# A change to a kernel

A Trainium2 kernel in raw Bass. Each change is traced through the code before it is run; then its result is given, and at the end why.

## The inputs

From the reference program:

~~~python
D_MODEL = 1024
BATCH = 1
SEQ = 256
DEPTH = 2
M_HEADS = 4
M_QK_DIM = 128
M_V_DIM = 256
M_QK_WIDTH = M_HEADS * M_QK_DIM
M_V_WIDTH = M_HEADS * M_V_DIM
M_CHUNK = 64
CONV_K = 4
A_Q_HEADS = 16
A_KV_HEADS = 4
A_HEAD_DIM = 64
A_GROUP = A_Q_HEADS // A_KV_HEADS
A_Q_WIDTH = A_Q_HEADS * A_HEAD_DIM
A_KV_WIDTH = A_KV_HEADS * A_HEAD_DIM
WINDOW = 128
N_BUCKETS = 32
MAX_DISTANCE = 128
D_FF = 4 * D_MODEL
EPS = 1e-6
IN_SIZES = (2 * M_QK_WIDTH, M_V_WIDTH, M_V_WIDTH, M_HEADS, M_HEADS,
            A_Q_WIDTH, A_KV_WIDTH, A_KV_WIDTH, D_MODEL, D_MODEL)
N_IN = sum(IN_SIZES)
DEPTH_2 = 1
HEAD_DIM = 64
N_HEADS_MOBA = 8
N_HEADS_SB = 8
W_MOBA = N_HEADS_MOBA * HEAD_DIM
W_SB = N_HEADS_SB * HEAD_DIM
MOBA_BLOCK = 256
MOBA_TOPK = 3
Q_CHUNK = 128
PEER_HEADS = 8
PEER_NKEYS = 128
PEER_N_EXPERTS = PEER_NKEYS * PEER_NKEYS
PEER_QDIM = 256
PEER_HALF = PEER_QDIM // 2
PEER_TOPK = 16
PEER_TOK_CHUNK = 128
RMS_EPS = 1e-6
IN_WIDTH = sum(IN_SPLITS)
_drawn_inputs = setup_inputs
def setup_inputs(seed=0):
    out = dict(first_inputs(seed))
    for name, value in second_inputs(seed + 1).items():
        if name != "x":
            out[name + "_2"] = value
    return out
def setup_inputs(seed=0):
    import zlib
    import numpy as np
    out = dict(_drawn_inputs(seed))
    spreads = {}
    factors = {'conv_b': 3.53,
     'b_igate': 64.0,
     'attn_sinks': 3.911,
     'norm1_g_2': 3.935,
     'norm2_g_2': 17.102,
     'final_norm_g_2': 27.971}
    for name, (base, spread) in spreads.items():
        noise = np.random.default_rng([zlib.crc32(name.encode()), seed]).standard_normal(out[name].shape)
        drawn = base * np.exp(spread * noise) if base else spread * noise
        out[name] = __import__('jax').numpy.asarray(drawn.astype(out[name].dtype))
    for name, factor in factors.items():
        out[name] = (out[name] * factor).astype(out[name].dtype)
    return out
~~~

## The kernel

This version passes the check below. Parts that the changes do not touch are left out, as marked.

~~~python
from contextlib import ExitStack, contextmanager
import numpy as np
import concourse.bass as bass
from concourse import mybir
F32 = mybir.dt.float32
F32R = mybir.dt.float32r
U32 = mybir.dt.uint32
I32 = mybir.dt.int32
ALU = mybir.AluOpType
ACT = mybir.ActivationFunctionType
X = mybir.AxisListType.X
P = 128
D, SEQ, DEPTH = 1024, 256, 2
TT = SEQ // P
KT = D // P
# ... lines 16 to 18 left out
M_HEADS, M_DK, M_DV = 4, 128, 256
# ... lines 20 to 28 left out
P_HEADS, P_KEYS, P_TOP = 8, 128, 16
HP = 2 * P_HEADS
SLOTS = P_HEADS * P_TOP
N_EXPERTS = P_KEYS * P_KEYS
RING = 3
RAW_RING = 3
UNIT = 2048
GATE_F = 64
ALL_HEADS = TT * P_HEADS
ITEMS = TT * SLOTS
# ... lines 39 to 42 left out
def route_after(g):
    first = {1: 3, 2: 14, 3: 24}.get(g, P_TOP * (g - 2) + 4)
# ... lines 45 to 47 left out
def ring_places():
    places = []
    for n in range(ITEMS):
        last = {p: m for m, p in enumerate(places)}
        places.append(min((p for p in range(PLACES) if OPEN_FROM[p] <= n), key=lambda p: (last.get(p, -1), p)))
    return places
PLACE = ring_places()
USER_BEFORE = [max((m for m in range(n) if PLACE[m] == PLACE[n]), default=None) for n in range(ITEMS)]
USES_BEFORE = [PLACE[:n].count(PLACE[n]) for n in range(ITEMS)]
SIGNALS = {
# ... lines 58 to 63 stand in the diff
    "hn_ready": "a tile is normed", "turned": "a tile of features is transposed, in PSUM",
    "x_hi": "its rounded part is made", "x_lo": "and the rest of it",
    "gate_loaded": "the gates' weights are here", "gate_hi": "their rounded part", "gate_lo": "and the rest",
    "gate_done": "their product", "gate_in": "with its bias", "gate_nabs": "minus |forget gate|", "gate_exp": "its exp",
    "gate_ln": "log(1 + exp)", "gate_row": "a step of the running sums", "gate_m": "the last one: -(B + M)",
    "gate_enm": "exp(-(B + M))", "columns_done": "a, -M and exp(-m) stand on columns, in PSUM", "acol_ready": "and in memory",
    "pads_ready": "ones beside the values, zeros before the first token", "conv_tap": "a tap of the convolution",
    "conv": "its last tap", "silu_sig": "the sigmoid of it", "silu": "its silu", "z_ready": "a - M of a head",
# ... lines 72 to 85 left out
    "g_loaded": "a norm's weights are here", "x_fin": "the first block's output", "x_gain": "half a tile ahead of its norm, times the norm's weights",
# ... lines 87 to 194 left out
SLOT = [g % RING for g in range(QUERY0 + 2)] + [(QUERY0 + h % 2) % RING for h in range(2, P_HEADS)]
USER = [max((v for v in range(g) if SLOT[v] == SLOT[g]), default=None) for g in range(len(SLOT))]
HOME = [g % RING for g in range(QUERY0 + 5)] + [RAW_RING + i for i in range(3)]
LAST_AT_HOME = [max((v for v in range(g) if HOME[v] == HOME[g]), default=None) for g in range(len(HOME))]
class Counts:
# ... lines 200 to 204 left out
    def mark(self, name, key=0, by=1):
        assert (name, self.scope, key) not in self.where, (name, key)
        self.total[name] = self.total.get(name, 0) + by
        self.where[name, self.scope, key] = self.total[name]
        return by
    def at(self, name, key=0, scope=None):
        return self.known.where[name, self.scope if scope is None else scope, key] if self.known else 1
    @contextmanager
    def within(self, scope):
        outer, self.scope = self.scope, scope
        yield
        self.scope = outer
    def unit(self, u):
        return DEPTH * NU + u if self.scope == "second" else self.scope * NU + u
def build(nc, A, out, known):
    counts = Counts(known)
    ctx = ExitStack()
    at, mark = counts.at, counts.mark
    S = {name: ctx.enter_context(nc.semaphore(name)) for name in SIGNALS}
    with ctx:
# ... lines 225 to 230 left out
        xa_hi, xa_lo, xb_hi, xb_lo = xa[:, 0], xa[:, 1], xb[:, 0], xb[:, 1]
        w_hi, w_lo = sb("w_hi", [P, RING, UNIT], F32R), sb("w_lo", [P, RING, UNIT], F32R)
# ... lines 233 to 235 left out
        x_res = sb("x_res", [P, TT, D])
        ident = sb("ident", [P, P])
# ... lines 238 to 253 left out
        raw = [view(f"raw{s}", s * UNIT, UNIT) for s in range(RAW_RING)]
# ... lines 255 to 279 left out
        gb = view("gb", o, KT * SEQ).rearrange("p (k t) -> p k t", k=KT)
        sm = view("sm", o, 2 * 384).rearrange("p (b c) -> p b c", b=2)
        o += KT * SEQ
        aq = view("aq", o, KT * SEQ).rearrange("p (k t) -> p k t", k=KT)
# ... lines 284 to 290 left out
        att_banks = ctx.enter_context(nc.psum_tensor("att", [P, 4, 512], F32))
        att = [att_banks[:, b, :] for b in range(4)]
        units, units2 = layer_units(), second_units()
# ... lines 294 to 312 left out
        g_mlp, g_next = area("mo", 0, D), area("mo", D, D)
# ... lines 314 to 354 left out
        def unit_dma(sp, u):
            g = counts.unit(u)
            src = A["units2"][u * P:(u + 1) * P, :] if counts.scope == "second" else A["units"][counts.scope, u * P:(u + 1) * P, :]
            if LAST_AT_HOME[g] is not None:
                sp.wait_ge(S["lo_ready"], LAST_AT_HOME[g] + 1)
            s = HOME[g]
            sp.dma_start(raw[s], src).then_inc(S[f"w_loaded{s}"], mark(f"w_loaded{s}", u, 16))
        def sync_program(sp):
# ... lines 363 to 370 stand in the diff
                for u, unit in enumerate(units):
                    if unit == ("mqk", 2, "F"):
                        if l > 0:
                            sp.wait_ge(S["gate_lo"], at("gate_lo", 0, l - 1))
                        sp.dma_start(gate_raw[:], A["gates"][l].rearrange("p (k n) -> p k n", k=KT)).then_inc(
                            S["gate_loaded"], mark("gate_loaded", 0, 16))
                    elif unit == ("aq", 0, "F") and l == 0:
                        sp.dma_start(bias, A["bias"].rearrange("p (h c) -> p h c", h=A_HEADS)).then_inc(
                            S["bias_loaded"], mark("bias_loaded", 0, 16))
                    elif unit == ("wo", 0, "T"):
                        sp.wait_ge(S["turned"], at("turned", ("hm", KT - 1)))
                        sp.dma_start(g_mlp, rows_of(A["norm_mlp_g"][l:l + 1, :])).then_inc(S["g_loaded"], mark("g_loaded", "mlp", 16))
                        after = A["norm_mix_g"][l + 1:l + 2, :] if l + 1 < DEPTH else A["norm1_g_2"]
                        sp.dma_start(g_next, rows_of(after)).then_inc(S["g_loaded"], mark("g_loaded", "next", 16))
                    elif unit == ("up", 2, "F") and l == DEPTH - 1:
# ... lines 386 to 392 stand in the diff
                    sp.wait_ge(S["pair_done"], at("pair_done", STEPS[-1]))
                    sp.dma_start(g_peer, rows_of(A["norm2_g_2"])).then_inc(S["g_loaded"], mark("g_loaded", "n2", 16))
                    sp.dma_start(g_last, rows_of(A["final_norm_g_2"].rearrange("(o d) -> o d", o=1))).then_inc(
                        S["g_last_loaded"], mark("g_last_loaded", 0, 16))
                    sp.wait_ge(S["x_lo"], at("x_lo", ("y2", KT - 1)))
                    for h in range(HP):
                        sp.dma_start(raw_keys[:, h, :], A["peer_sub_keys_2"][0, h // 2, h % 2]).then_inc(
# ... lines 400 to 402 left out
            for h in (0, 1, 2, 5, 6, 7, 3, 4):
                if h == 5:
                    sp.wait_ge(S["pair_mx"], at("pair_mx", (PAIRS - 1, 1, 1)))
                elif h == 7:
                    sp.wait_ge(S["y_ready"], at("y_ready", 3))
                unit_dma(sp, at_unit2["pq", h])
            sp.wait_ge(S["final_ready"], at("final_ready"))
            sp.dma_start(out[0, 0:P, :], x_res[:, 0, :]).then_inc(S["out_stored"], 16)
            sp.wait_ge(S["half_ready"], at("half_ready"))
            sp.dma_start(out[0, P:2 * P, 0:512], x_res[:, 1, 0:512]).then_inc(S["out_stored"], 16)
            sp.wait_ge(S["out_stored"], 48)
        def split_hi(act, u):
            g = counts.unit(u)
            s = SLOT[g]
            if USER[g] is not None:
                act.wait_ge(S["unit_done"], USER[g] + 1)
            act.wait_ge(S[f"w_loaded{HOME[g]}"], at(f"w_loaded{HOME[g]}", u))
            nc.scalar.copy(w_hi[:, s, :], raw[HOME[g]]).then_inc(S["hi_ready"], 1)
        def split_lo(dve, u):
            g = counts.unit(u)
# ... lines 423 to 428 stand in the diff
            pool.wait_ge(S["hi_ready"], g + 1)
            pool.wait_ge(S["lo_ready"], g)
            nc.gpsimd.tensor_tensor(w_lo[:, s, :], raw[HOME[g]], w_hi[:, s, :].bitcast(F32), ALU.subtract).then_inc(S["lo_ready"], 1)
        def passes(out_, lh, ll, rh, rl, first, last):
            nc.tensor.matmul(out_, lh, rh, start=first, stop=False)
            nc.tensor.matmul(out_, ll, rh, start=False, stop=False)
            return nc.tensor.matmul(out_, lh, rl, start=False, stop=last)
        def unit_f(banks, s, xh, xl, key, turned=None, between=lambda: None):
# ... lines 437 to 446 left out
        def unit_wide(banks, s, x2, key, between=lambda: None):
# ... lines 448 to 456 left out
        def unit_y(banks, s, xh, xl, key, turned=None):
# ... lines 458 to 467 left out
        def unit_v(banks, s, xh, xl, key):
            h, lw = whi(s, "F"), wlo(s, "F")
            for t in range(TT):
                for k in range(8):
                    tok = slice(t * P, (t + 1) * P)
                    m = passes(banks[0][:, t * 256:(t + 1) * 256], xh[:, k, tok], xl[:, k, tok],
                               h[:, k, :], lw[:, k, :], k == 0, k == 7)
            m.then_inc(S["unit_done"], mark("unit_done", key))
        def half_t(banks, s, xh, xl, t, k0, first, last, ks=range(4)):
            h, lw = whi(s, "T"), wlo(s, "T")
            tok = slice(t * P, (t + 1) * P)
            for k in ks:
# ... lines 480 to 492 stand in the diff
                    if t == 0:
                        m.then_inc(S["tile_done"], mark("tile_done", (tag, n_)))
                    else:
                        m.then_inc(S["unit_done"], mark("unit_done", ("u", u)))
        def unit_t(banks, s, xh, xl, k0, first, last, key, between=lambda: None):
            for t in range(TT):
                if t == 1:
                    between()
                m = half_t(banks, s, xh, xl, t, k0, first, last)
            m.then_inc(S["unit_done"], mark("unit_done", key))
        ssq, rstd = small[:, 0:2], small[:, 2:4]
        gain_ssq, fin_ms, fin_eps, fin_rstd = (small[:, 124 + 2 * i:126 + 2 * i] for i in range(4))
        eps_d, eps_v, idle, zero_all, idle_dve = small[:, 240:242], small[:, 242:250], small[:, 251:252], small[:, 252:253], small[:, 253:254]
# ... lines 506 to 512 stand in the diff
                act.wait_ge(S["x_peer"], at("x_peer", (t, 1)))
            else:
                act.wait_ge(S["emptied_dve"], at("emptied_dve", ("wo" if tag == "mlp" else "mix", 2 + t)))
            nc.scalar.activation(junk[:, t, :], x_res[:, t, :], ACT.Square, scale=D ** -0.5, accum_out=ssq[:, t:t + 1]).then_inc(
                S["ssq_ready"], mark("ssq_ready", (tag, t)))
# ... lines 518 to 524 left out
        def norm_dve(dve, tag, t, g):
            dve.wait_ge(S["rstd_ready"], at("rstd_ready", (tag, t)))
            for b in range(2):
                half = slice(512 * b, 512 * b + 512)
                nc.vector.scalar_tensor_tensor(hn[:, t, half], x_res[:, t, half], rstd[:, t:t + 1], g[:, half], ALU.mult, ALU.mult).then_inc(
                    S["hn_ready"], mark("hn_ready", (tag, t, b)))
        def tile_pe(pe, tag, t):
            for k in range(KT):
                if k % 4 == 0:
                    pe.wait_ge(S["hn_ready"], at("hn_ready", (tag, t, k // 4)))
                m = nc.tensor.transpose(att[2 * t + k // 4][:, (k % 4) * P:(k % 4 + 1) * P], hn[:, t, k * P:(k + 1) * P], ident[:])
                if k % 4 == 3:
                    m.then_inc(S["turned"], mark("turned", (tag, t, k // 4)))
        def tile_act(act, dst_hi, tag, t):
            for b in range(2):
                act.wait_ge(S["turned"], at("turned", (tag, t, b)))
                nc.scalar.copy(dst_hi[:, 4 * b:4 * b + 4, t * P:(t + 1) * P], att[2 * t + b][:].rearrange("p (k n) -> p k n", k=4)).then_inc(
                    S["x_hi"], mark("x_hi", (tag, t, b)))
        def tile_dve(dve, dst_hi, dst_lo, tag, t, halves=range(2)):
            for b in halves:
                dve.wait_ge(S["x_hi"], at("x_hi", (tag, t, b)))
                nc.vector.tensor_tensor(dst_lo[:, 4 * b:4 * b + 4, t * P:(t + 1) * P], att[2 * t + b][:].rearrange("p (k n) -> p k n", k=4),
                                        dst_hi[:, 4 * b:4 * b + 4, t * P:(t + 1) * P].bitcast(F32), ALU.subtract).then_inc(
                    S["x_lo"], mark("x_lo", (tag, t, b)))
# ... lines 549 to 561 left out
        def turn_dve(dve, dst_hi, dst_lo, tag, scale, kts=KT):
            for k in range(kts):
                dve.wait_ge(S["x_hi"], at("x_hi", (tag, k | 1)))
                ps = att[k // 2][:, (k % 2) * SEQ:(k % 2 + 1) * SEQ]
                nc.vector.scalar_tensor_tensor(dst_lo[:, k, :], ps, scale(k), dst_hi[:, k, :].bitcast(F32),
                                                   ALU.mult, ALU.subtract).then_inc(S["x_lo"], mark("x_lo", (tag, k)))
        g_i, g_f, g_n, g_e = gates[:, 0, :], gates[:, 1, :], gates[:, 2, :], gates[:, 3, :]
        g_B, g_a, g_M, g_m = gates[:, 4, :], gates[:, 5, :], gates[:, 6, :], gates[:, 7, :]
# ... lines 570 to 603 left out
        TURNED_WITHIN = {("mo", 3): 0, ("ga", 1): 1, ("ga", 3): 2, ("gb", 1): 3}
        SCORED_UNITS = {at_unit[after]: j for after, j in SCORED_AFTER.items()}
        SPLIT_EARLY = {at_unit[after] + 3 for after in SCORED_AFTER}
        def emptied(eng, name, i):
            eng.wait_ge(S["emptied_act" if name in BY_ACT else "emptied_dve"], at("emptied_act" if name in BY_ACT else "emptied_dve", (name, i)))
        def layer_pe(pe, l):
# ... lines 610 to 616 stand in the diff
                        pe.wait_ge(S["y_lo"], at("y_lo", 2 * i + 1))
                    if name == "down" and i % 2 == 0:
                        pe.wait_ge(S["ff_lo"], at("ff_lo", i + 1))
                xh, xl = (xb_hi, xb_lo) if name in ("bm", "wo", "down") else (xa_hi, xa_lo)
                return BANKS[name, i], SLOT[counts.unit(u)], xh, xl
# ... lines 622 to 629 left out
            def gate_products():
                pe.wait_ge(S["gate_lo"], at("gate_lo"))
                for k in range(KT):
                    m = passes(att[0][0:GW, 0:SEQ], gate_hi[:, k, :], gate_lo[:, k, :], xa_hi[:, k, :], xa_lo[:, k, :],
                               k == 0, k == KT - 1)
                m.then_inc(S["gate_done"], mark("gate_done"))
# ... lines 636 to 643 stand in the diff
                        m = nc.tensor.matmul(att[2][:, (2 * n_ + t) * 4:(2 * n_ + t) * 4 + 4], row[:, t * P:(t + 1) * P],
                                             ident[0:4, 0:4], start=True, stop=True)
                m.then_inc(S["columns_done"], mark("columns_done"))
            def kq(h):
# ... lines 648 to 686 left out
            def turn_probs(j):
                for c in range(3):
                    if c < 2:
                        pe.wait_ge(S["probs_scaled"], at("probs_scaled", (j, c)))
                    for g in range(GROUP):
                        m = nc.tensor.transpose(att[c][:, g * P:(g + 1) * P], lg[:, g, c * P:(c + 1) * P], ident[:])
                    m.then_inc(S["probs_turned"], mark("probs_turned", (j, c)))
# ... lines 694 to 704 left out
            def turn_hm():
                pe.wait_ge(S["ha_ready"], at("ha_ready", A_KV - 1))
                turn_pe(pe, lambda k, t: mo[:, t, k * P:(k + 1) * P], "hm", [("hm_ready", (0, 3)), ("hm_ready", (1, 3))])
            def early_tile(later):
                with counts.within(later):
                    tile_pe(pe, "mix", 0)
            if l == 0:
                tile_pe(pe, "mix", 0)
            for u, (name, i, kind) in enumerate(units):
                if (name, i) in (("mv", 1), ("wo", 3), ("up", 1), ("down", 15)):
# ... lines 715 to 721 stand in the diff
                    by_tile(pe, step, u, (0, 4), (True, False), (False, True), "up", lambda t: tile_pe(pe, "mlp", 1) if t == 0 else None, "mlp")
                elif (name, i) == ("down", 14):
                    by_tile(pe, step, u, (4, 4), (False, False), (True, True), "down",
                            lambda t: early_tile(l + 1) if t == 1 and l + 1 < DEPTH else None)
# ... lines 726 to 732 stand in the diff
                        unit_f(b, s, xh, xl, ("u", u), {("bm", 0): "hm", ("ba", 0): "ha"}.get((name, i)), between)
                    elif kind == "V":
                        unit_v(b, s, xh, xl, ("u", u))
                    elif name == "down":
                        unit_t(b, s, xh, xl, 4 * (i // 2 % 2), i < 2, False, ("u", u))
                    else:
                        unit_t(b, s, xh, xl, 4 * (i % 2), i % 2 == 0, i % 2 == 1, ("u", u), between)
# ... lines 740 to 762 left out
        def layer_act(act, l):
            def unit(name, i):
                act.wait_ge(S["unit_done"], at("unit_done", ("u", at_unit[name, i])))
            def gate_split():
                act.wait_ge(S["gate_loaded"], at("gate_loaded"))
                nc.scalar.copy(gate_hi, gate_raw[:]).then_inc(S["gate_hi"], mark("gate_hi"))
# ... lines 769 to 784 left out
            def num_take(h):
                for t in range(TT):
                    act.wait_ge(S["num_done"], at("num_done", (h, t)))
                    nc.scalar.copy(num[:, t, h, :], att[t][:, 0:VW]).then_inc(S["num_ready"], mark("num_ready", (h, t)))
# ... lines 789 to 807 left out
            def probs_take(j):
                if j >= 1:
                    act.wait_ge(S["pv_done"], at("pv_done", j - 1))
                for c in range(3):
                    act.wait_ge(S["probs_turned"], at("probs_turned", (j, c)))
                    nc.scalar.copy(pT[:, c, :, :], att[c][:].rearrange("p (h k) -> p h k", h=GROUP)).then_inc(
                        S["pT_ready"], mark("pT_ready", (j, c)))
            def ha_rounded():
                act.wait_ge(S["ha_ready"], at("ha_ready", A_KV - 1))
                unit("gb", 3)
                for k in range(0, KT, 2):
                    nc.scalar.copy(xa_hi[:, k:k + 2, :], ha[:, k:k + 2, :]).then_inc(S["x_hi"], mark("x_hi", ("ha", k + 1)))
# ... lines 820 to 822 left out
            def take(name, i):
                b = BANKS[name, i]
                if name == "mqk":
                    unit(name, i)
                    nc.scalar.copy(mqk[:, 2 * i:2 * i + 2, CONV_K - 1:CW], b[0][:].rearrange("p (n t) -> p n t", n=2)).then_inc(
                        S["emptied_act"], mark("emptied_act", (name, i)))
                elif name == "aq":
                    unit(name, i)
                    nc.scalar.mul(aq[:, 2 * i:2 * i + 2, :], b[0][:].rearrange("p (n t) -> p n t", n=2), A_DH ** -0.5).then_inc(
                        S["emptied_act"], mark("emptied_act", (name, i)))
                elif name == "av":
                    unit(name, i)
                    nc.scalar.copy(av, b[0][:].rearrange("p (t v) -> p t v", t=TT)).then_inc(
                        S["emptied_act"], mark("emptied_act", (name, i)))
                elif name == "mv" and i % 2 == 1:
                    unit(name, i)
                    for t in range(TT):
                        nc.scalar.copy(mv[:, t, i - 1:i + 1, 0:M_DV], b[t][:].rearrange("p (h v) -> p h v", h=2)).then_inc(
                            S["emptied_act"], mark("emptied_act", (name, i - 1 + t)))
                elif name == "ba":
                    act.wait_ge(S["y_ready"], at("y_ready", i))
                    nc.scalar.copy(xb_hi[:, 2 * i:2 * i + 2, :], ga[:, 2 * i:2 * i + 2, :]).then_inc(S["y_hi"], mark("y_hi", i))
                elif name == "up":
                    k0 = 4 * (i // 2 % 2) + 2 * (i % 2)
# ... lines 847 to 852 left out
                            S["ff_sq"], mark("ff_sq", i))
                        act.wait_ge(S["ff_sq"], at("ff_sq", i))
                    else:
                        act.wait_ge(S["ff_relu"], at("ff_relu", i))
# ... lines 857 to 870 stand in the diff
                    split_hi(act, u + 2)
                if (name, i) in TURNED_WITHIN:
                    probs_take(TURNED_WITHIN[name, i])
                if (name, i) == ("up", 2):
# ... lines 875 to 918 left out
        def mlp_add(dve, layer, half, t):
            with counts.within(layer):
                if t == 0:
                    dve.wait_ge(S["tile_done"], at("tile_done", ("down", half)))
                else:
                    dve.wait_ge(S["unit_done"], counts.unit(at_unit["down", 14 + half]) + 1)
                piece = x_res[:, t, 512 * half:512 * half + 512]
                nc.vector.tensor_tensor(piece, BANKS["down", 14 + half][t][:], piece, ALU.add).then_inc(
                    S["mlp_added"], mark("mlp_added", (half, t)))
        def layer_dve(dve, l):
            def unit(name, i):
                dve.wait_ge(S["unit_done"], at("unit_done", ("u", at_unit[name, i])))
            def gate_split():
                dve.wait_ge(S["gate_hi"], at("gate_hi"))
                nc.vector.tensor_tensor(gate_lo, gate_raw[:], gate_hi.bitcast(F32), ALU.subtract).then_inc(
                    S["gate_lo"], mark("gate_lo"))
            def gate_start():
                dve.wait_ge(S["gate_done"], at("gate_done"))
                bi, bf = gate_b[0:M_HEADS, l:l + 1], gate_b[GATE_F:GATE_F + M_HEADS, l:l + 1]
                nc.vector.tensor_scalar(g_i, att[0][0:M_HEADS, 0:SEQ], bi, None, ALU.add).then_inc(
                    S["gate_in"], mark("gate_in", 0))
                nc.vector.tensor_scalar(g_f, att[0][GATE_F:GATE_F + M_HEADS, 0:SEQ], bf, None, ALU.add).then_inc(
# ... lines 941 to 944 left out
            def gate_rows():
                dve.wait_ge(S["gate_ln"], at("gate_ln"))
                nc.vector.scalar_tensor_tensor(g_n, g_f, 0.0, g_e, ALU.min, ALU.subtract).then_inc(
# ... lines 948 to 952 left out
                nc.vector.tensor_tensor(g_a, g_i, g_B, ALU.subtract).then_inc(S["gate_row"], mark("gate_row", 2))
# ... lines 954 to 957 left out
                nc.vector.tensor_scalar(g_M, g_f, -1.0, None, ALU.mult).then_inc(S["gate_row"], mark("gate_row", 4))
                nc.vector.scalar_tensor_tensor(g_m, g_B, -1.0, g_f, ALU.mult, ALU.subtract).then_inc(
# ... lines 960 to 1011 left out
            def logits(j):
# ... lines 1013 to 1020 left out
                for t in range(TT):
# ... lines 1022 to 1035 left out
                    nc.vector.tensor_tensor(esink[:, 4 * t:4 * t + 4], negm[:, 4 * t:4 * t + 4], sink, ALU.subtract).then_inc(
                        S["sink_diff"], mark("sink_diff", (j, t)))
            def normalise(j):
                for t in range(TT):
# ... lines 1040 to 1047 left out
                    nc.vector.tensor_tensor(p, p, r.unsqueeze(2).broadcast_to([P, GROUP, width]), ALU.mult).then_inc(
# ... lines 1049 to 1054 left out
            def ha_rest():
                for k in range(0, KT, 2):
                    dve.wait_ge(S["x_hi"], at("x_hi", ("ha", k + 1)))
                    nc.vector.tensor_tensor(xa_lo[:, k:k + 2, :], ha[:, k:k + 2, :], xa_hi[:, k:k + 2, :].bitcast(F32),
                                            ALU.subtract).then_inc(S["x_lo"], mark("x_lo", ("ha", k + 1)))
            def take(name, i):
                b = BANKS[name, i]
                if name == "ak":
                    unit(name, i)
                    for odd in range(2):
                        ps = b[0][64 * odd:64 * odd + 64, :].rearrange("p (j t) -> p j t", j=2)
                        for half in range(2):
                            last = (odd, half) == (1, 1)
                            nc.vector.tensor_copy(ak[64 * half:64 * half + 64, odd::2, :], ps).then_inc(
# ... lines 1069 to 1080 left out
                elif name in ("bm", "ba"):
# ... lines 1082 to 1087 left out
                    if name == "ba":
# ... lines 1089 to 1092 left out
                        nc.vector.tensor_tensor(xb_lo[:, 2 * i:2 * i + 2, :], y, xb_hi[:, 2 * i:2 * i + 2, :].bitcast(F32),
                                                    ALU.subtract).then_inc(S["y_lo"], mark("y_lo", i))
# ... lines 1095 to 1098 left out
                elif name == "up":
                    k0 = 4 * (i // 2 % 2) + 2 * (i % 2)
# ... lines 1101 to 1121 left out
            def ff_rest(i):
                k0 = 4 * (i // 2 % 2) + 2 * (i % 2)
                dve.wait_ge(S["ff_hi"], at("ff_hi", i))
                nc.vector.tensor_tensor(xb_lo[:, k0:k0 + 2, :], sq[:, 2 + i % 2, :].rearrange("p (n t) -> p n t", n=2),
                                            xb_hi[:, k0:k0 + 2, :].bitcast(F32), ALU.subtract).then_inc(
                    S["ff_lo"], mark("ff_lo", i))
            def wo_add(half, t):
# ... lines 1129 to 1150 stand in the diff
            for u, (name, i, kind) in enumerate(units):
                if u - 1 in SCORED_UNITS:
                    normalise(SCORED_UNITS[u - 1])
                if 0 < u < NU - 2 and (name, i) not in (("wo", 3), ("up", 0)) and u + 2 not in SPLIT_EARLY:
                    split_lo(dve, u + 2)
# ... lines 1156 to 1195 left out
                elif (name, i) == ("wo", 3):
                    dve.wait_ge(S["tile_done"], at("tile_done", ("wo", 1)))
                    wo_add(1, 0)
                    dve.wait_ge(S["g_loaded"], at("g_loaded", "mlp"))
# ... lines 1200 to 1205 left out
                    dve.wait_ge(S["lo_ready"], counts.unit(at_unit["up", 2]))
                    split_lo(dve, at_unit["up", 2])
        def layer_pool(pool, l):
# ... lines 1209 to 1221 left out
            for t in range(TT):
                pool.wait_ge(S["consts"], at("consts", "ident", "start"))
                d = zw[:, :, 0:P] if t == 0 else zw[:, :, SEQ:384]
                nc.gpsimd.affine_select(out=d, in_=d, compare_op=ALU.is_ge, fill=NEG, base=0,
                                            pattern=[[0, M_HEADS], [1, P]], channel_multiplier=-1).then_inc(
# ... lines 1227 to 1239 left out
        def start_pool(pool):
            counts.scope = "start"
            nc.gpsimd.memset(ident[:], 0.0).then_inc(S["consts"], mark("consts", "zero"))
# ... lines 1243 to 1248 left out
            nc.gpsimd.affine_select(out=ident[:], in_=ident[:], compare_op=ALU.not_equal, fill=1.0, base=0,
                                        pattern=[[-1, P]], channel_multiplier=1).then_inc(S["consts"], mark("consts", "ident"))
# ... lines 1251 to 1255 left out
        def start_pe(pe):
            counts.scope = "start"
            pe.wait_ge(S["consts"], at("consts", "ident"))
        def start_act(act):
            counts.scope = "start"
            act.dma_start(columns[:], A["columns"]).then_inc(S["params_loaded"], mark("params_loaded", 0, 16))
# ... lines 1262 to 1293 left out
        def second_pe(pe):
            def operands(u, first_time=True):
                name, i, kind = units2[u]
                if first_time:
                    pe.wait_ge(S["lo_ready"], counts.unit(u) + 1)
# ... lines 1299 to 1302 left out
                xh, xl = (xb_hi, xb_lo) if name in ("yab", "pq") else (xa_hi, xa_lo)
# ... lines 1304 to 1324 left out
            def product(tag, p):
# ... lines 1326 to 1328 left out
                for e in range(2):
                    h = 2 * p + e
                    v0, v1 = v[:, 0, h * DH2:(h + 1) * DH2], v[:, 1, h * DH2:(h + 1) * DH2]
                    first, second = (att[2 + t][DH2 * e:DH2 * e + DH2, 3 * P:4 * P] for t in range(TT))
# ... lines 1333 to 1359 left out
            def first_queries():
                pe.wait_ge(S["lo_ready"], QUERY0 + 1)
# ... lines 1362 to 1383 left out
            def other_queries(h):
                b, s, xh, xl = operands(at_unit2["pq", h])
                unit_f(b, s, xh, xl, ("u", at_unit2["pq", h]))
            def query_piece(h, piece):
                u = at_unit2["pq", h]
                if piece == 0:
                    b, s, xh, xl = operands(u)
                else:
                    b, s, xh, xl = operands(u, False)
                hi, lo = whi(s, "F"), wlo(s, "F")
                n_, k0 = piece // 4, 2 * (piece % 4)
# ... lines 1395 to 1399 left out
            def row_times_coefficient(n):
                t = n // SLOTS
                first, last = n % SLOTS == 0, n in (SLOTS - 1, ITEMS - 2)
# ... lines 1403 to 1407 left out
                if n == SLOTS:
                    for n_ in range(2):
                        nc.tensor.matmul(row_sums[t][n_][:], ident[:], x_res[:, t, 512 * n_:512 * n_ + 512], start=True, stop=False)
                    first = False
# ... lines 1412 to 1415 left out
                nc.tensor.matmul(row_sums[t][1][:], diag[n % 4], rows_ring[PLACE[n]][:, D + 512:ROW], start=first,
                                 stop=last).then_inc(S["rows_multiplied"], 1)
            tile_pe(pe, "n1", 0)
            for u, (name, i, kind) in enumerate(units2):
# ... lines 1420 to 1427 left out
                    by_tile(pe, operands, u, (0, 4), (True, False), (False, True), "mix",
                            lambda t: tile_pe(pe, "n2", 0) if t == 1 else None)
                else:
                    b, s, xh, xl = operands(u)
                    between = (lambda: turned(*late)) if late else (lambda: None)
# ... lines 1433 to 1456 left out
        def second_act(act):
            def unit(name, i):
                act.wait_ge(S["unit_done"], at("unit_done", ("u", at_unit2[name, i])))
            def weights(tag, p):
                if tag == "m":
                    act.wait_ge(S["pair_negm"], at("pair_negm", p))
                    for e in range(2):
                        for t in range(TT):
                            piece = lg2[:, e, 0:P] if t == 0 else lg2[:, e, P:3 * P]
                            last = (e, t) == (1, 1)
# ... lines 1467 to 1478 left out
            def probs_take(tag, p):
# ... lines 1480 to 1482 left out
                for e in range(2):
                    act.wait_ge(S["pair_turned"], at("pair_turned", (tag, p, e)))
                    nc.scalar.copy(pT2[:, e, :, :], att[2 + e][:, 0:384].rearrange("p (c k) -> p c k", c=3)).then_inc(
# ... lines 1486 to 1631 left out
        def second_dve(dve):
            def unit(name, i):
                dve.wait_ge(S["unit_done"], at("unit_done", ("u", at_unit2[name, i])))
# ... lines 1635 to 1700 left out
                nc.vector.tensor_tensor(piece, BANKS["mix", 2 * half][t][:], piece, ALU.add).then_inc(
                    S["emptied_dve"], mark("emptied_dve", ("mix", 2 * half + t)))
# ... lines 1703 to 1795 left out
            def last_tile():
                for n_ in range(2):
                    half = slice(512 * n_, 512 * n_ + 512)
# ... lines 1799 to 1806 left out
                for n_ in range(2):
                    half = slice(512 * n_, 512 * n_ + 512)
# ... lines 1809 to 1833 left out
            def add_and_gain(half, t):
                mlp_add(dve, DEPTH - 1, half, t)
                dve.wait_ge(S["mlp_added"], at("mlp_added", (half, t), DEPTH - 1))
                cols = slice(512 * half, 512 * half + 512)
                nc.vector.tensor_tensor(hn[:, t, cols], x_res[:, t, cols], g_row[:, cols], ALU.mult).then_inc(
                    S["x_gain"], mark("x_gain", (t, half)))
            def both_norms(t):
                dve.wait_ge(S["rstd_ready"], at("rstd_ready", ("n1", t)))
                for b in range(2):
                    half = slice(512 * b, 512 * b + 512)
# ... lines 1844 to 2004 left out
def kernel(**inputs):
# ... lines 2006 to 2015 left out
    for _ in range(2):
        nc = bacc.Bacc("TRN2", target_bir_lowering=False, num_devices=1)
        A = {n[3:]: nc.dram_tensor(n, a.shape, F32, kind="ExternalInput").ap() for n, a in arrays.items()}
# ... lines 2019 to 2022 left out
~~~

## The check

Each version is built for the chip and then run in the instruction-level simulator with its race detector on. The run must end, and the outputs must be finite and agree with the reference within bounds. A version can fail by a data race, a semaphore race, a deadlock, NaN or inf, wrong values, a read of memory that it has not written, or a refusal by the build. The simulator fills memory that was never written with NaN and refuses most reads of bytes that still belong to an earlier tile.

## Change 1, to the kernel above

~~~diff
--- before.py
+++ after.py
@@ -58,6 +58,8 @@
     "consts": "a constant has been made", "x_loaded": "the tokens are here", "params_loaded": "a small parameter is here",
     "bias_loaded": "the window's biases are here",
     "hi_ready": "a unit's rounded part is made", "lo_ready": "and the rest of it: its raw slot is free",
+    "first_hi": "the rounded part of half of the first unit", "first_lo": "and the rest of it",
+    "first_loaded": "half of the first unit is here", "x_loaded_too": "the second tile of tokens is here",
     "unit_done": "TensorE is through with a unit", "tile_done": "and with its first tile of tokens", "emptied_act": "ScalarE has emptied a product's bank",
     "emptied_dve": "VectorE has emptied a product's bank",
     "ssq_ready": "a tile's mean square", "ms_ready": "that with eps", "rstd_ready": "one over their root",
@@ -363,8 +365,11 @@
             def rows_of(w):
                 return w.broadcast_to([P, D])
             counts.scope = "start"
-            for t in range(TT):
-                sp.dma_start(x_res[:, t, :], A["x"][0, t * P:(t + 1) * P, :]).then_inc(S["x_loaded"], mark("x_loaded", t, 16))
+            def tokens(t):
+                with counts.within("start"):
+                    sp.dma_start(x_res[:, t, :], A["x"][0, t * P:(t + 1) * P, :]).then_inc(
+                        S["x_loaded" if t == 0 else "x_loaded_too"], 16)
+            tokens(0)
             sp.dma_start(g_next, rows_of(A["norm_mix_g"][0:1, :])).then_inc(S["g_loaded"], mark("g_loaded", "mix", 16))
             for l in range(DEPTH):
                 counts.scope = l
@@ -386,7 +391,14 @@
                         sp.wait_ge(S["mx_ready"], at("mx_ready", (A_KV - 1, 1, GROUP - 1)))
                         sp.dma_start(g_row, rows_of(A["final_norm_g"].rearrange("(o d) -> o d", o=1))).then_inc(
                             S["g_loaded"], mark("g_loaded", "fin", 16))
-                    unit_dma(sp, u)
+                    if (l, u) == (0, 0):
+                        for half in range(2):
+                            cols = slice(half * UNIT // 2, (half + 1) * UNIT // 2)
+                            sp.dma_start(raw[HOME[0]][:, cols], A["units"][0, 0:P, cols]).then_inc(
+                                S["first_loaded" if half == 0 else f"w_loaded{HOME[0]}"], mark("first_loaded" if half == 0 else f"w_loaded{HOME[0]}", 0, 16))
+                        tokens(1)
+                    else:
+                        unit_dma(sp, u)
             counts.scope = "second"
             for u, unit in enumerate(units2):
                 if unit == ("mix", 0, "T"):
@@ -423,6 +435,15 @@
             s = SLOT[g]
             dve.wait_ge(S["hi_ready"], g + 1)
             nc.vector.tensor_tensor(w_lo[:, s, :], raw[HOME[g]], w_hi[:, s, :].bitcast(F32), ALU.subtract).then_inc(S["lo_ready"], 1)
+        def first_hi(act, half):
+            cols = slice(half * UNIT // 2, (half + 1) * UNIT // 2)
+            act.wait_ge(S["first_loaded" if half == 0 else f"w_loaded{HOME[0]}"], 16)
+            nc.scalar.copy(w_hi[:, SLOT[0], cols], raw[HOME[0]][:, cols]).then_inc(S["first_hi" if half == 0 else "hi_ready"], 1)
+        def first_lo(dve, half):
+            cols = slice(half * UNIT // 2, (half + 1) * UNIT // 2)
+            dve.wait_ge(S["first_hi" if half == 0 else "hi_ready"], 1)
+            nc.vector.tensor_tensor(w_lo[:, SLOT[0], cols], raw[HOME[0]][:, cols], w_hi[:, SLOT[0], cols].bitcast(F32), ALU.subtract).then_inc(
+                S["first_lo" if half == 0 else "lo_ready"], 1)
         def split_lo_by_pool(pool, u):
             g = counts.unit(u)
             s = SLOT[g]
@@ -480,13 +501,18 @@
                 m = passes(banks[t][:], xh[:, k0 + k, tok], xl[:, k0 + k, tok], h[:, k, :], lw[:, k, :],
                            first and k == 0, last and k == 3)
             return m
-        def by_tile(pe, operands, ua, k0, first, last, tag, between=lambda t: None, normed=None):
+        def by_tile(pe, operands, ua, k0, first, last, tag, between=lambda t: None, normed=None, in_halves=False):
             for t in range(TT):
                 for n_, u in enumerate((ua, ua + 1)):
                     b, s, xh, xl = operands(u, t == 0)
                     if normed:
                         pe.wait_ge(S["x_lo"], at("x_lo", (normed, t, n_)))
-                    half_t(b, s, xh, xl, t, k0[n_], first[n_], last[n_], range(3))
+                    if in_halves and t == n_ == 0:
+                        half_t(b, s, xh, xl, t, k0[n_], first[n_], last[n_], range(2))
+                        pe.wait_ge(S["lo_ready"], 1)
+                        half_t(b, s, xh, xl, t, k0[n_], first[n_], last[n_], range(2, 3))
+                    else:
+                        half_t(b, s, xh, xl, t, k0[n_], first[n_], last[n_], range(3))
                     if n_ == 1:
                         between(t)
                     m = half_t(b, s, xh, xl, t, k0[n_], first[n_], last[n_], range(3, 4))
@@ -506,7 +532,7 @@
         junk = hn
         def norm_act(act, tag, t):
             if tag == "mix" and counts.scope == 0:
-                act.wait_ge(S["x_loaded"], at("x_loaded", t, "start"))
+                act.wait_ge(S["x_loaded" if t == 0 else "x_loaded_too"], 16)
             elif tag == "mix":
                 act.wait_ge(S["mlp_added"], at("mlp_added", (1, t), counts.scope - 1))
             elif tag == "last":
@@ -610,7 +636,10 @@
             def step(u, first_time=True):
                 name, i, kind = units[u]
                 if first_time:
-                    pe.wait_ge(S["lo_ready"], counts.unit(u) + 1)
+                    if (l, u) == (0, 0):
+                        pe.wait_ge(S["first_lo"], 1)
+                    else:
+                        pe.wait_ge(S["lo_ready"], counts.unit(u) + 1)
                     for p in BEFORE.get((name, i), []):
                         emptied(pe, *p)
                     if name == "wo" and i < 2:
@@ -636,8 +665,9 @@
             def gate_columns():
                 pe.wait_ge(S["gate_m"], at("gate_m"))
                 for h in range(M_HEADS):
-                    m = nc.tensor.matmul(att[h // 2][:, (h % 2) * SEQ:(h % 2 + 1) * SEQ], ident[0:M_HEADS, h:h + 1].broadcast_to([M_HEADS, P]), g_M,
-                                         start=True, stop=True)
+                    nc.tensor.matmul(att[h // 2][:, (h % 2) * SEQ:(h % 2 + 1) * SEQ], ident[0:M_HEADS, h:h + 1].broadcast_to([M_HEADS, P]), g_M,
+                                     start=True, stop=True)
+            def gate_more_columns():
                 pe.wait_ge(S["gate_enm"], at("gate_enm"))
                 for n_, row in enumerate((g_a, g_m)):
                     for t in range(TT):
@@ -715,7 +745,7 @@
                     continue
                 if (name, i) == ("mv", 0):
                     by_tile(pe, step, u, (0, 4), (True, False), (False, True), "mv",
-                            lambda t: tile_pe(pe, "mix", 1) if t == 0 else None, "mix")
+                            lambda t: tile_pe(pe, "mix", 1) if t == 0 else None, "mix", l == 0)
                 elif (name, i) == ("wo", 2):
                     by_tile(pe, step, u, (0, 4), (True, False), (False, True), "wo", lambda t: tile_pe(pe, "mlp", 0) if t == 1 else None)
                 elif (name, i) == ("up", 0):
@@ -726,7 +756,8 @@
                 else:
                     b, s, xh, xl = step(u)
                     j = TURNED_WITHIN.get((name, i))
-                    between = turn_hm if (name, i) == ("gb", 3) else (lambda: None) if j is None else (lambda: turn_probs(j))
+                    within = {("gb", 3): turn_hm, ("aq", 1): gate_more_columns}.get((name, i), lambda: None)
+                    between = within if j is None else (lambda: turn_probs(j))
                     if name in ("ga", "gb") or name == "up" and i >= 4:
                         unit_wide(b, s, xa, ("u", u), between)
                     elif kind == "F":
@@ -857,14 +888,23 @@
                         act.wait_ge(S["unit_done"], at("unit_done", ("u", at_unit["down", 2 * (i // 2 - 2) + 1])))
                     nc.scalar.copy(xb_hi[:, k0:k0 + 2, :], sq[:, 2 + i % 2, :].rearrange("p (n t) -> p n t", n=2)).then_inc(
                         S["ff_hi"], mark("ff_hi", i))
-            split_hi(act, 0)
-            norm_act(act, "mix", 0)
-            split_hi(act, 1)
-            tile_act(act, xa_hi, "mix", 0)
-            norm_act(act, "mix", 1)
-            split_hi(act, 2)
+            if l == 0:
+                norm_act(act, "mix", 0)
+                first_hi(act, 0)
+                first_hi(act, 1)
+                tile_act(act, xa_hi, "mix", 0)
+                norm_act(act, "mix", 1)
+                split_hi(act, 1)
+            else:
+                split_hi(act, 0)
+                norm_act(act, "mix", 0)
+                split_hi(act, 1)
+                tile_act(act, xa_hi, "mix", 0)
+                norm_act(act, "mix", 1)
+                split_hi(act, 2)
             tile_act(act, xa_hi, "mix", 1)
             if l == 0:
+                split_hi(act, 2)
                 act.wait_ge(S["params_loaded"], at("params_loaded", 0, "start"))
             for u, (name, i, kind) in enumerate(units):
                 if 0 < u < NU - 2 and (name, i) not in (("wo", 3), ("up", 0)) and u + 2 not in SPLIT_EARLY:
@@ -1129,22 +1169,24 @@
                 piece = x_res[:, t, 512 * half:512 * (half + 1)]
                 nc.vector.tensor_tensor(piece, BANKS["wo", 2 * half][t][:], piece, ALU.add).then_inc(
                     S["emptied_dve"], mark("emptied_dve", ("wo", 2 * half + t)))
-            split_lo(dve, 0)
-            if l > 0:
+            if l == 0:
+                dve.wait_ge(S["g_loaded"], at("g_loaded", "mix", "start"))
+                norm_dve(dve, "mix", 0, g_next)
+                for half in range(2):
+                    first_lo(dve, half)
+                    tile_dve(dve, xa_hi, xa_lo, "mix", 0, [half])
+                split_lo(dve, 1)
+                norm_dve(dve, "mix", 1, g_next)
+            else:
+                split_lo(dve, 0)
                 mlp_add(dve, l - 1, 0, 0)
                 mlp_add(dve, l - 1, 1, 0)
                 dve.wait_ge(S["g_loaded"], at("g_loaded", "next", l - 1))
-            else:
-                dve.wait_ge(S["g_loaded"], at("g_loaded", "mix", "start"))
-            norm_dve(dve, "mix", 0, g_next)
-            if l > 0:
+                norm_dve(dve, "mix", 0, g_next)
                 mlp_add(dve, l - 1, 0, 1)
-            tile_dve(dve, xa_hi, xa_lo, "mix", 0)
-            if l > 0:
+                tile_dve(dve, xa_hi, xa_lo, "mix", 0)
                 mlp_add(dve, l - 1, 1, 1)
-            else:
-                split_lo(dve, 1)
-            norm_dve(dve, "mix", 1, g_next)
+                norm_dve(dve, "mix", 1, g_next)
             tile_dve(dve, xa_hi, xa_lo, "mix", 1)
             dve.wait_ge(S["lo_ready"], counts.unit(2))
             split_lo(dve, 2)
~~~

### Trace

1. The diff hunk by hunk.
- `SIGNALS`: four new semaphores, `first_hi`, `first_lo`, `first_loaded`, `x_loaded_too`.
- `sync_program`: token tile 0 on `x_loaded`, tile 1 moved later on `x_loaded_too`. Unit 0 is loaded in two halves of 1024 columns into `raw[0]`, on `first_loaded` and `w_loaded0`.
- New `first_hi` and `first_lo`: halves of `w_hi` and `w_lo`, slot 0.
- `by_tile`: `in_halves`, with a `lo_ready` wait between k=1 and k=2.
- `norm_act`: literal waits of 16 for layer 0.
- `step`: unit 0 of layer 0 waits on `first_lo`.
- `gate_columns` is split. `gate_more_columns`, which writes `att[2]` and raises `columns_done`, moves into the unit `("aq", 1)`.
- `layer_act` and `layer_dve`: new opening order for l = 0.

2. Loads. SP issues tokens(0), `g_next`, then at (0,0) half 0 (columns 0:1024, `first_loaded` 16), half 1 (1024:2048, `w_loaded0` 16), tokens(1), then unit 1 by `unit_dma`. Could one wait be met by the other half's completions? Each half has its own semaphore, and so has each token tile. The Trainium skill's DMA page says that two DMAs in flight on one semaphore can satisfy an early wait; the tokens shared `x_loaded` before and no longer do. The mark on `w_loaded0` uses key 0 and by 16, as `unit_dma` would for u = 0, so unit 3 still reads 32. `x_loaded` is no longer marked; the only printed `at("x_loaded", ...)` is the one replaced in `norm_act`.

3. Who reads `x_res[:, 1, :]` before tokens(1) lands? ACT's Square in `norm_act("mix", 1)` waits `x_loaded_too` >= 16. VectorE's `norm_dve("mix", 1)` waits `rstd_ready`, which follows that Square. That closes both reads.

4. ScalarE in layer 0. The order is norm 0, `first_hi(0)` (waits `first_loaded` 16, raises `first_hi` to 1), `first_hi(1)` (waits `w_loaded0` 16, raises `hi_ready` to 1), tile_act 0, norm 1, `split_hi(1)` (`hi_ready` 2), tile_act 1, `split_hi(2)` (`hi_ready` 3), then the loop's u = 1 calls `split_hi(3)` (`hi_ready` 4). `split_lo` waits g + 1, so units 1, 2 and 3 want 2, 3 and 4. The counts agree. `USER` is None for units 0 to 2, because `SLOT` is 0, 1, 2.

5. VectorE in layer 0. The order is `g_loaded`, norm_dve 0, `first_lo(0)` (waits `first_hi` 1, raises `first_lo` to 1), tile_dve half 0, `first_lo(1)` (waits `hi_ready` 1, raises `lo_ready` to 1), tile_dve half 1, `split_lo(1)` (waits `hi_ready` 2, raises `lo_ready` to 2), norm_dve 1, tile_dve 1, wait `lo_ready` >= 2, `split_lo(2)`. The `x_lo` marks come as (mix,0,0), then (mix,0,1), then tile 1, in program order, so `at` gives matching values. The call `tile_dve(..., [half])` fits its `halves` argument.

6. Is there a cycle among the three engines? PE's `tile_pe("mix", 0)` needs only `hn_ready` from norm_dve 0, which needs ACT's norm 0 and `g_loaded`. Then `turned` lets tile_act 0 run, then `x_hi` frees tile_dve. PE's unit 0 needs `first_lo` 1, `x_lo` (mix,0,0) and `lo_ready` 1. PE's unit 1 needs `lo_ready` 2, hence `split_hi(1)`, which ACT reaches after norm 1 without waiting for PE's unit 0. norm_dve 1 follows `split_lo(1)`; PE's `between(0)` transposes tile 1 after k = 0..2 of unit 1. tile_act 1 then runs, since `split_hi(1)` lies before it. `split_hi(2)` waits only for its load, and `split_lo(2)` for `hi_ready` 3. No back edge appears. Lines 518 to 524, between `norm_act` and `norm_dve`, are left out; the printed `norm_dve` supplies nothing to them.

7. TensorE and halves. For a "T" unit, `half_t` multiplies 512 output columns for each of four k values, so the 2048 columns would split as k 0,1 in half 0 and k 2,3 in half 1; the view `whi` is left out, but 4 x 512 = 2048 leaves that reading. With `in_halves`, t = n_ = 0 runs k = 0,1 after `first_lo` 1, waits `lo_ready` 1, runs k = 2, then k = 3 later. The start flag falls at k = 0 only and nothing is multiplied twice. `w_hi` half 0 is ordered before PE through `first_hi` to `first_lo`; half 1 through `hi_ready` to `lo_ready`. At t = 1 PE is already past both waits.

8. Reuse of `raw[0]`. Unit 3's load waits `lo_ready` >= 1, raised by `first_lo(1)`. Does `first_lo(0)` finish reading half 0 first? It is earlier on VectorE, which the Trainium skill's tensor engine page calls strict FIFO; the vector page adds that a later instruction normally starts after the pipe is empty, and tile_dve half 0 lies between. ACT's read of half 0 precedes through `first_hi`. Slot 0 of `w_hi` is rewritten by unit 3 only after `unit_done` >= 1, so PE is through with both halves.

9. `hn[:, 1]` is the Square's junk output in norm 1, then VectorE writes it after `rstd_ready`; PE meanwhile reads `hn[:, 0]` only. No overlap.

10. Layers l > 0. ACT's list is the old one verbatim. VectorE's is `split_lo(0)`, two `mlp_add`, `g_loaded`, norm 0, `mlp_add(0,1)`, tile 0, `mlp_add(1,1)`, norm 1: the old sequence with its branches folded. `in_halves` is False there and `step` takes the `lo_ready` branch.

11. Gate columns. `gate_columns` now writes `att[0]` and `att[1]` after `gate_m` and raises nothing; `gate_more_columns` waits `gate_enm`, writes `att[2]`, raises `columns_done` once per layer. Could a reader of `att[0..1]` lose its signal? If it waits `columns_done`, that increment comes later on PE, whose matmuls complete in order, so it covers the earlier ones. ("aq", 1) has kind "F", is not in `TURNED_WITHIN`, and reaches `unit_f(..., between)`; `m` is local to the new function and assigned in its loop. The place where `gate_columns` is called, and ACT's order of `gate_enm` against its take of `("aq", 1)`, are left out. A cycle would need ACT to make `gate_enm` after that take; nothing printed shows it.

12. Operands: the halves keep partitions and dtypes; `w_hi[:, 0, cols].bitcast(F32)` is the same kind of operand as before, and two SBUF inputs start at partition 0. Semaphores grow by four; the total cannot be formed.

13. Weighing. The riskiest new access is the overwrite of `raw[0]` by unit 3 against `first_lo(0)`, closed by VectorE's order before the increment of `lo_ready`. The remaining doubt is the unseen call place of `gate_columns`. No printed line gives a fault, so the forecast is a pass.

Verdict before the run: it passes the check (chance of passing: 85 in 100).

### Result

The version passed the check. It also gave the right result on a Trainium2 chip.

## Why change 1 passed

A near version failed with a semaphore race:

~~~text
SemaphoreRace: Activation (I-1718) waits for semaphore $101 x_loaded >= 16, which can be met by SP (I-62) (incremented it to 16) and also by SP (I-66) (incremented it to 32): on hardware the wait may pass after either.
~~~

From that version to this one:

~~~diff
--- before.py
+++ after.py
@@ -60,4 +60,5 @@
     "hi_ready": "a unit's rounded part is made", "lo_ready": "and the rest of it: its raw slot is free",
     "first_hi": "the rounded part of half of the first unit", "first_lo": "and the rest of it",
+    "first_loaded": "half of the first unit is here", "x_loaded_too": "the second tile of tokens is here",
     "unit_done": "TensorE is through with a unit", "tile_done": "and with its first tile of tokens", "emptied_act": "ScalarE has emptied a product's bank",
     "emptied_dve": "VectorE has emptied a product's bank",
@@ -367,5 +368,6 @@
             def tokens(t):
                 with counts.within("start"):
-                    sp.dma_start(x_res[:, t, :], A["x"][0, t * P:(t + 1) * P, :]).then_inc(S["x_loaded"], mark("x_loaded", t, 16))
+                    sp.dma_start(x_res[:, t, :], A["x"][0, t * P:(t + 1) * P, :]).then_inc(
+                        S["x_loaded" if t == 0 else "x_loaded_too"], 16)
             tokens(0)
             sp.dma_start(g_next, rows_of(A["norm_mix_g"][0:1, :])).then_inc(S["g_loaded"], mark("g_loaded", "mix", 16))
@@ -394,5 +396,5 @@
                             cols = slice(half * UNIT // 2, (half + 1) * UNIT // 2)
                             sp.dma_start(raw[HOME[0]][:, cols], A["units"][0, 0:P, cols]).then_inc(
-                                S[f"w_loaded{HOME[0]}"], mark(f"w_loaded{HOME[0]}", ("half", half) if half == 0 else 0, 16))
+                                S["first_loaded" if half == 0 else f"w_loaded{HOME[0]}"], mark("first_loaded" if half == 0 else f"w_loaded{HOME[0]}", 0, 16))
                         tokens(1)
                     else:
@@ -436,5 +438,5 @@
         def first_hi(act, half):
             cols = slice(half * UNIT // 2, (half + 1) * UNIT // 2)
-            act.wait_ge(S[f"w_loaded{HOME[0]}"], at(f"w_loaded{HOME[0]}", ("half", 0) if half == 0 else 0))
+            act.wait_ge(S["first_loaded" if half == 0 else f"w_loaded{HOME[0]}"], 16)
             nc.scalar.copy(w_hi[:, SLOT[0], cols], raw[HOME[0]][:, cols]).then_inc(S["first_hi" if half == 0 else "hi_ready"], 1)
         def first_lo(dve, half):
@@ -531,5 +533,5 @@
         def norm_act(act, tag, t):
             if tag == "mix" and counts.scope == 0:
-                act.wait_ge(S["x_loaded"], at("x_loaded", t, "start"))
+                act.wait_ge(S["x_loaded" if t == 0 else "x_loaded_too"], 16)
             elif tag == "mix":
                 act.wait_ge(S["mlp_added"], at("mlp_added", (1, t), counts.scope - 1))
~~~

The place most open to breakage is the wait for the first token tile. ScalarE now opens layer 0 with `norm_act(act, "mix", 0)`, before any wait on a weight load. The line that keeps it right is `S["x_loaded" if t == 0 else "x_loaded_too"], 16)`, matched in `norm_act`.

In the near version both tiles raised `x_loaded`. The message names Activation (I-1718) waiting for 16, which SP (I-62) reaching 16 or SP (I-66) reaching 32 could meet. The rule comes from the message, and the Trainium skill's DMA page agrees: with two DMAs in flight on one semaphore, an early wait may pass on increments mixed from both.

The passing kernel before the change also shared `x_loaded`. There `split_hi(act, 0)` came first and waited on unit 0's load, issued after both token tiles. The DMA page says each engine's semaphore write lands after that engine's earlier writes, so that wait likely put both tiles' increments before the wait for 16. The change removed that lead.

The halves of unit 0 shared `w_loaded0` in the near version with the same shape; `first_loaded` separates them. The message does not name that pair, so a race there is likely, not run.

The trace in hindsight. The forecast was right. Step 2 decided it: it asked whether one wait could be met by the other transfer's completions and closed it with separate semaphores for the token tiles and the halves. It did not say why sharing had been safe before. Recounted, unit 3 reads 32 on `w_loaded0`, and the `hi_ready` and `lo_ready` counts hold. Step 11 rested on left-out lines (the call place of `gate_columns`, the order around `gate_enm`, the kind of `("aq", 1)`), step 7 on the unseen view `whi`, and step 12 could not total the semaphores. The pass settles, for the check, the build's acceptance and the absence of a cycle there; the chip run gave the right result.

To carry over. When a reordering moves a wait ahead of others on its engine, or splits one load into several, check whether each partial wait on a DMA semaphore can be met by another transfer's increments that are ordered neither after the wait nor after the increments it counts.
